# A change to a kernel

A Trainium2 kernel in Tile. Each change is traced through the code before it is run; then its result is given, and at the end why.

## The inputs

From the reference program:

~~~python
D_MODEL = 1024
BATCH = 1
SEQ = 512
DEPTH = 2
N_MIXERS = 2
N_A = (DEPTH + 1) // 2
N_B = DEPTH // 2
D_RNN = D_MODEL
LRU_BLOCKS = 16
LRU_BW = D_RNN // LRU_BLOCKS
LRU_CONV = 4
LRU_C = 8.0
RWKV_N = 64
RWKV_H = D_MODEL // RWKV_N
R_DECAY = 64
R_AAA = 64
R_GATE = 160
GN_EPS = 64e-5
D_FF = 3 * D_MODEL
FFN_CONV = 3
RMS_EPS = 1e-6
kernel_name = 'hybrid_rglru_rwkv7_convffn'
_drawn_inputs = setup_inputs
def setup_inputs(seed: int = 0) -> dict:
    key = jax.random.key(seed)
    ks = iter(jax.random.split(key, 48))
    f32 = jnp.float32
    nrm = lambda shape, scale: jax.random.normal(next(ks), shape, f32) * scale
    uni = lambda shape, lo, hi: jax.random.uniform(next(ks), shape, f32, lo, hi)
    d = D_MODEL
    u_a = uni((N_A, D_RNN), 0.9, 0.999)
    a_init = u_a ** (1.0 / LRU_C)
    return {
        'x': nrm((BATCH, SEQ, d), 1.0),
        'lru_norm': 1.0 + nrm((N_A, d), 0.02),
        'lru_w_in': nrm((N_A, d, 2 * D_RNN), d ** -0.5),
        'lru_b_in': nrm((N_A, 2 * D_RNN), 0.01),
        'lru_conv_w': nrm((N_A, LRU_CONV, D_RNN), LRU_CONV ** -0.5),
        'lru_conv_b': nrm((N_A, D_RNN), 0.01),
        'lru_gate_w': nrm((N_A, 2, LRU_BLOCKS, LRU_BW, LRU_BW), LRU_BW ** -0.5),
        'lru_gate_b': nrm((N_A, 2, LRU_BLOCKS, LRU_BW), 0.01),
        'lru_lambda': jnp.log(a_init) - jnp.log1p(-a_init),
        'lru_w_out': nrm((N_A, D_RNN, d), D_RNN ** -0.5),
        'lru_b_out': nrm((N_A, d), 0.01),
        'rwkv_norm': 1.0 + nrm((N_B, d), 0.02),
        'rwkv_mix': uni((N_B, 6, d), 0.0, 1.0),
        'rwkv_w_rkv': nrm((N_B, 3, d, d), d ** -0.5),
        'rwkv_w0': uni((N_B, d), -5.0, -1.0),
        'rwkv_w1': nrm((N_B, d, R_DECAY), d ** -0.5),
        'rwkv_w2': nrm((N_B, R_DECAY, d), 0.1 * R_DECAY ** -0.5),
        'rwkv_a0': nrm((N_B, d), 0.1),
        'rwkv_a1': nrm((N_B, d, R_AAA), d ** -0.5),
        'rwkv_a2': nrm((N_B, R_AAA, d), 0.1 * R_AAA ** -0.5),
        'rwkv_g1': nrm((N_B, d, R_GATE), d ** -0.5),
        'rwkv_g2': nrm((N_B, R_GATE, d), R_GATE ** -0.5),
        'rwkv_k_k': 0.85 + nrm((N_B, d), 0.05),
        'rwkv_k_a': 1.0 + nrm((N_B, d), 0.05),
        'rwkv_r_k': nrm((N_B, RWKV_H, RWKV_N), 0.1),
        'rwkv_ln_w': 1.0 + nrm((N_B, d), 0.02),
        'rwkv_ln_b': nrm((N_B, d), 0.01),
        'rwkv_w_out': nrm((N_B, d, d), d ** -0.5),
        'ffn_norm': 1.0 + nrm((DEPTH, d), 0.02),
        'ffn_w_up': nrm((DEPTH, d, 2 * D_FF), d ** -0.5),
        'ffn_conv_w': nrm((DEPTH, FFN_CONV, D_FF), FFN_CONV ** -0.5),
        'ffn_conv_b': nrm((DEPTH, D_FF), 0.01),
        'ffn_w_down': nrm((DEPTH, D_FF, d), D_FF ** -0.5),
        'final_norm': 1.0 + nrm((d,), 0.02),
    }
def setup_inputs(seed=0):
    import zlib
    import numpy as np
    out = dict(_drawn_inputs(seed))
    spreads = {}
    factors = {'lru_norm': 3.71,
     'lru_gate_b': 8.0,
     'lru_b_out': 16.467,
     'rwkv_norm': 3.418,
     'rwkv_w1': 8.0,
     'rwkv_w2': 8.0,
     'rwkv_a0': 2.97,
     'rwkv_a1': 3.14,
     'rwkv_a2': 3.123,
     'rwkv_k_k': 3.48,
     'rwkv_ln_w': 50.344,
     'rwkv_ln_b': 64.0,
     'ffn_conv_b': 28.751,
     'final_norm': 8.036,
     'ffn_norm': 8.0}
    for name, (base, spread) in spreads.items():
        noise = np.random.default_rng([zlib.crc32(name.encode()), seed]).standard_normal(out[name].shape)
        drawn = base * np.exp(spread * noise) if base else spread * noise
        out[name] = __import__('jax').numpy.asarray(drawn.astype(out[name].dtype))
    for name, factor in factors.items():
        out[name] = (out[name] * factor).astype(out[name].dtype)
    return out
~~~

## The kernel

This version passes the check below. Parts that the changes do not touch are left out, as marked.

~~~python
from contextlib import ExitStack
import concourse.bass as bass
import concourse.tile as tile
from concourse import mybir
from concourse.masks import make_identity
F32 = mybir.dt.float32
F32R = mybir.dt.float32r
AF = mybir.ActivationFunctionType
ALU = mybir.AluOpType
AX = mybir.AxisListType
PSUM = bass.MemoryType.PSUM
DRAM = bass.MemoryType.DRAM
NOSYNC = mybir.DependencyInfo(mybir.DependencyClass.NoSync, mybir.DependencyReason.DATA)
P = 128
D = 1024
T = 512
KB = D // P
DFF = 3072
FB = DFF // P
C = 64
NC = T // C
EPS = 1e-6
GN_EPS = 64e-5
DECAY_C = 0.6065306597126334
N4 = 21
WARM = 17
HALVES = (3, 5, 7, 9, 11)
PARAMS = [
    [("lru_b_in", 16), ("lru_conv_w", 32), ("lru_conv_b", 8),
     ("lru_gate_b", 16), ("lru_lambda", 8), ("lru_b_out", 8),
     ("rwkv_norm", 8), ("rwkv_w0", 8), ("rwkv_a0", 8), ("rwkv_k_k", 8), ("lru_norm", 8)],
    [("rwkv_mix", 48), ("rwkv_k_a", 8), ("rwkv_r_k", 8), ("rwkv_ln_w", 8),
# ... lines 33 to 37 left out
    def full(name, lead, groups):
        for g in groups:
            for k in range(0, 8, 2):
                yield name, lead, k * P, g * 512, 2
# ... lines 42 to 59 left out
class Kernel:
    def __init__(self, ctx, tc, I, out):
        self.ctx, self.tc, self.nc, self.I, self.out = ctx, tc, tc.nc, I, out
    def mm3(self, ps, w, x, start, stop, more=False):
        wh, wl = w
        xh, xl = x
        mm = lambda *a, **kw: self.nc.tensor.matmul(ps, *a, skip_group_check=more, **kw)
        mm(wh, xh, start=start, stop=False)
        mm(wh, xl, start=False, stop=False)
        mm(wl, xh, start=False, stop=stop)
    def push(self, task, lane=0):
        self.tasks[lane].append(task)
    def background(self, n, lane=0):
        tasks = self.tasks[lane]
        self.due[lane] += n
        while self.due[lane] >= 1:
            self.due[lane] -= 1
            while tasks and next(tasks[0], None) is None:
                tasks.pop(0)
    def need(self, what):
        while what not in self.done:
            self.background(1)
    def drain(self):
        for lane, tasks in enumerate(self.tasks):
            while tasks:
                self.background(1, lane)
        self.due = [0, 0, 0]
    def bank(self, name="ps"):
        return self.psum.tile([P, 512], F32, tag="bank", name=name, bufs=8)
    def b4(self, dt, shape, name):
        return self.xsp.tile([P] + list(shape), dt, tag="b4", name=name, bufs=N4)
    def pair(self, name):
        t = self.b4(F32R, (2, T), name)
        return t[:, 0], t[:, 1]
    def split(self, src, hi, lo, dve=False, pin=False):
        put = (self.nc.vector.tensor_copy if dve else self.nc.scalar.copy)(hi, src)
        if pin:
            self.tc.keep_in_program_order(put)
        self.pin(put)
        self.pin(self.nc.vector.tensor_tensor(lo, src, hi.bitcast(F32), ALU.subtract))
    def pin(self, ins):
        return self.tc.keep_in_program_order(ins) if self.starting else ins
    def plan_weights(self):
        I = self.I
# ... lines 104 to 106 left out
        def piece(w, r0, c0, k):
            return I["weights"][index[w + (r0, c0, k)]].rearrange("p (k c) -> p k c", k=k)
        def add(w, r0, c0, k=2):
            plan.append((piece(w, r0, c0, k), k, False, None))
        def full(w, groups, rows=8):
            for g in groups:
                for k in range(0, rows, 2):
                    add(w, k * P, g * 512)
        def ffn(l):
            up, dn = ("ffn_w_up", (l,)), ("ffn_w_down", (l,))
            def gu(six):
                for n in range(2 * six, 2 * six + 2):
                    self.quads.append(len(plan))
                    a = lambda i, j: piece(up, j * 512, (1 - i) * DFF + n * 256, 4)
                    if n in HALVES:
                        for first, more in (((0, 0), None), ((1, 1), (1, 0)), ((0, 1), None), ((1, 0), (0, 0)), ((1, 1), None)):
                            plan.append((a(*first), 4, True, more and a(*more)))
                    else:
                        for i, j in ((1, 0), (0, 0), (1, 1), (0, 1)):
                            plan.append((a(i, j), 4, False, None))
                self.quads.append(len(plan))
            def dd(row, n):
                for g in range(2):
                    for k in range(0, n, 2):
                        add(dn, row + k * P, g * 512)
# ... lines 132 to 152 left out
    def weights_load(self, upto):
        while self.n_load < min(upto, len(self.plan)):
# ... lines 155 to 159 left out
            else:
                for j in range(k):
                    self.nc.sync.dma_start(raw[:, j], src[:, j])
                    if j == 0:
                        self.nc.sync.dma_start(self.pv[:, 0:P], self.I["params"][:, 0:P])
            if more is not None:
                self.nc.gpsimd.dma_start(raw, more, accum_op=ALU.add)
            self.loaded[i] = raw
            self.n_load += 1
    def weights_split(self, upto, pin=False, between=None):
        while self.n_split < min(upto, len(self.plan)):
            i = self.n_split
# ... lines 172 to 179 left out
            for j in range(k) if i == 0 else [slice(0, k)]:
                self.split(raw[:, j], hi[:, j], lo[:, j], dve=i == 0 and j == 0, pin=pin)
                if j == 0:
                    between()
            self.splitted[i] = (hi, lo)
            self.n_split += 1
    def next_weights(self, ahead=2):
        while self.plan[self.n_used][2]:
            self.n_used += 1
        i = self.n_used
        self.weights_load(i + 3)
        self.weights_split(i + ahead)
        self.n_used += 1
        return self.splitted.pop(i)
    def project_gen(self, xs, evac, nob=4, kb=8, kc=2, join=2, early=None, x0=0, ahead=2):
        pss = [self.bank(f"acc{o}") for o in range(nob)]
        n = kb // kc
        for cs in [[c] for c in range(n - join)] + [list(range(max(n - join, 0), n))]:
            first = early and cs[0] == 0
            ws = [self.next_weights(1 if first else ahead) for _ in cs]
            if first:
                (wh, wl), = ws
                for part, (w, x) in enumerate(((wh, xs[0][0]), (wl, xs[0][0]), (wh, xs[0][1]))):
                    for o in range(nob):
                        ins = self.nc.tensor.matmul(pss[o], w[:, 0, o * P : (o + 1) * P], x, start=part == 0, stop=False)
                        self.tc.keep_in_program_order(ins)
                early()
                self.weights_split(2, pin=True)
            for o in range(nob):
                for c, (wh, wl) in zip(cs, ws):
                    for k in range(1 if first else 0, kc):
# ... lines 211 to 213 left out
                        if k % 2:
# ... lines 215 to 218 left out
                            yield c + 1 if last else c if half else 0
    def project(self, *args, after=None, rate=2, rate1=0, **kw):
        for c in self.project_gen(*args, **kw):
            self.background(rate)
            self.background(rate1, 1)
            if c and after:
                after(c - 1)
    def setup(self):
        self.tasks, self.due, self.done, self.starting = ([], [], []), [0, 0, 0], set(), True
        nc, tc, ctx = self.nc, self.tc, self.ctx
        self.const = ctx.enter_context(tc.tile_pool(name="const", bufs=1))
        self.psum = ctx.enter_context(tc.tile_pool(name="psum", bufs=1, space=PSUM))
        self.xsp = ctx.enter_context(tc.tile_pool(name="xsp", bufs=1))
        dram = ctx.enter_context(tc.tile_pool(name="dram", bufs=1, space=DRAM))
        self.xd = dram.tile([P, KB, T], F32, name="xd")
        self.tgd = dram.tile([160, T], F32, name="tgd")
        c = self.const
        self.x = c.tile([P, KB, T], F32, tag="x", name="x", bufs=1)
        c.tile([P, 24], F32, name="pad")
        self.ident = c.tile([P, P], F32, name="ident")
        make_identity(nc, self.ident)
        self.inv_d = c.tile([P, 1], F32, name="inv_d")
        nc.vector.memset(self.inv_d, 1.0 / D)
        self.mhalf = c.tile([P, 1], F32, name="mhalf")
        nc.scalar.mul(self.mhalf, self.inv_d, -0.5 * D)
        self.pv = c.tile([P, 4 * P], F32, name="pv")
# ... lines 245 to 250 left out
    def params_rest(self):
        nc = self.nc
        self.om = self.const.tile([P, 48], F32, name="om")
        self.oka = self.const.tile([P, 8], F32, name="oka")
        self.nkk = self.const.tile([P, 8], F32, name="nkk")
        pin = self.tc.keep_in_program_order
        pin(nc.vector.tensor_scalar(self.om, self.vec("rwkv_mix", 0, 48), -1.0, 1.0, ALU.mult, ALU.add))
        pin(nc.vector.tensor_scalar(self.oka, self.vec("rwkv_k_a", 0, 8), -1.0, 1.0, ALU.mult, ALU.add))
        pin(nc.vector.tensor_scalar(self.nkk, self.vec("rwkv_k_k", 0, 8), -1.0, None, ALU.mult))
        yield 1
    def vec(self, name, i, n=1):
        c = self.col[name] + i
        return self.pv[:, c : c + n]
    def norm_begin(self):
        self.sqacc = self.xsp.tile([P, T], F32, tag="sq", name="sqacc", bufs=3)
    def scaled_block(self, cb, gain, room=None):
        nc = self.nc
        xb = self.x[:, cb, :]
        hi, lo = room or self.pair(f"xs{cb}")
        self.pin(nc.scalar.mul(hi, xb, gain))
        self.pin(nc.vector.scalar_tensor_tensor(lo, xb, gain, hi.bitcast(F32), ALU.mult, ALU.subtract))
        return hi, lo
    def norm_block(self, cb, gain, room=None):
        x = self.scaled_block(cb, gain, room)
        self.squares(cb)
        return x
    def squares(self, cb):
        nc, xb = self.nc, self.x[:, cb, :]
        if cb == 0:
            self.pin(nc.scalar.activation(self.sqacc, xb, AF.Square))
        else:
            sq = self.xsp.tile([P, T], F32, tag="sq", name="sq", bufs=3)
            self.pin(nc.scalar.activation(sq, xb, AF.Square))
            self.pin(nc.vector.tensor_tensor(self.sqacc, self.sqacc, sq, ALU.add))
    def norm_end(self, rbs):
        nc = self.nc
        ps = self.bank("ssq")
        for b in range(4):
            nc.tensor.matmul(ps[:, b : b + 1], self.sqacc[:, b * P : (b + 1) * P], self.inv_d, start=True, stop=True)
        ms = self.xsp.tile([P, 4], F32, tag="ms", name="ms", bufs=2)
        self.pin(nc.vector.tensor_scalar(ms, ps[:, :4], EPS, None, ALU.add))
        yield from self.inverse_root(ms, rbs)
    def inverse_root(self, ms, rbs):
        nc = self.nc
        rs = self.rs = self.xsp.tile([P, 4], F32, tag="rs", name="rs", bufs=2)
        nc.gpsimd.tensor_tensor(rs, ms, self.mhalf.to_broadcast([P, 4]), ALU.pow)
        yield 1
        pb = self.bank("rbc")
        for b in range(4):
            nc.tensor.matmul(pb[:, b * P : (b + 1) * P], rs[:, b : b + 1].to_broadcast([P, P]), self.ident, start=True, stop=True)
        rb = self.xsp.tile([P, T], F32, tag="sq", name="rb", bufs=3)
        nc.scalar.copy(rb, pb)
        rbs.append(rb)
        yield 1
# ... lines 305 to 319 left out
        def block(cb):
            xs.append(self.scaled_block(cb, self.vec("lru_norm", cb)))
        return xs, block
    def lru(self):
        nc, tc, I = self.nc, self.tc, self.I
        xs, block = self.load_x()
        with tc.tile_pool(name="lru", bufs=1) as pool:
            def t(tag, bufs, dt=F32, n=T):
                return pool.tile([P, n], dt, tag=tag, name=tag, bufs=bufs)
            self.weights_split(1, between=lambda: block(0))
            def blocks():
                for cb in range(2, KB):
                    block(cb)
                    yield 1
                for cb in range(KB):
                    self.squares(cb)
                    yield 1
                self.done.add("squares")
            pool.tile([P, 56], F32, name="pad")
            gh = pool.tile([P, 8, P], F32R, name="gh")
            gl = pool.tile([P, 8, P], F32R, name="gl")
            nsp, sp, hsp, cb2, nb, gbi = (pool.tile([P, 8], F32, name=n) for n in ("nsp8", "sp8", "hsp8", "cb2", "nb", "gbi"))
            half = lambda e: slice(e * 64, e * 64 + 64)
            inorder = {}
            def behind(name, ins):
                if name in inorder:
                    tc.add_manual_dep(ins.ins, inorder[name].ins.name, NOSYNC, reason="tables")
                return ins
            def gate_weights():
                lam = self.vec("lru_lambda", 0, 8)
                y, s, s2 = (pool.tile([P, 8], F32, name=n) for n in ("spy", "sps", "sps2"))
                self.pin(nc.scalar.activation(y, lam, AF.Abs))
                nc.scalar.activation(y, y, AF.Exp, scale=-1.0)
                nc.vector.tensor_scalar(s, y, 2.0, None, ALU.add)
                nc.vector.reciprocal(s, s)
                nc.vector.tensor_tensor(s, s, y, ALU.mult)
                nc.vector.tensor_tensor(s2, s, s, ALU.mult)
                nc.vector.tensor_scalar(sp, s2, 1.0 / 17, None, ALU.mult)
                yield 1
                for j in range(7, 0, -1):
                    nc.vector.scalar_tensor_tensor(sp, sp, 1.0 / (2 * j + 1), s2, ALU.add, ALU.mult)
                nc.vector.tensor_scalar(sp, sp, 1.0, None, ALU.add)
                yield 1
                nc.vector.tensor_tensor(sp, sp, s, ALU.mult)
                nc.vector.tensor_scalar(sp, sp, 16.0, None, ALU.mult)
                nc.vector.tensor_scalar(s, lam, -8.0, 0.0, ALU.mult, ALU.max)
                nc.vector.tensor_tensor(sp, sp, s, ALU.add)
                nc.vector.tensor_scalar(nsp, sp, -1.0, None, ALU.mult)
                nc.vector.tensor_scalar(hsp, sp, 0.5, None, ALU.mult)
                bu = self.vec("lru_b_in", 8, 8)
                self.pin(nc.vector.tensor_tensor(cb2, self.vec("lru_conv_w", 0, 8), self.vec("lru_conv_w", 8, 8), ALU.add))
                for j in range(2, 4):
                    nc.vector.tensor_tensor(cb2, cb2, self.vec("lru_conv_w", 8 * j, 8), ALU.add)
                nc.vector.tensor_tensor(cb2, cb2, bu, ALU.mult)
                nc.vector.tensor_tensor(cb2, cb2, self.vec("lru_conv_b", 0, 8), ALU.add)
                self.pin(nc.vector.tensor_scalar(nb, bu, -1.0, None, ALU.mult))
                yield 1
                for e in range(2):
                    self.pin(nc.scalar.copy(gbi[half(1 - e)], self.vec("lru_gate_b", 8, 8)[half(e)]))
                yield from self.params_rest()
                self.starting = False
                graw = self.b4(F32, (8, P), "graw")
                nc.sync.dma_start(graw, I["gates"])
                yield 1
                yield 1
                self.split(graw, gh, gl)
                yield 1
            st, us, rbs = {}, {}, []
            root = self.norm_end(rbs)
            held = []
            def taken(o, ps):
                held.append((o, ps))
                if o == 0:
                    self.need("squares")
                    next(root)
                elif o == 2:
                    next(root)
                while rbs and held:
                    take(*held.pop(0))
            def take(b, ps):
                u = us[b] = t("u", 4, n=T + 3)
                nc.vector.tensor_copy(u[:, 0:3], nb[:, b : b + 1].to_broadcast([P, 3]))
                nc.vector.tensor_tensor(u[:, 3:], ps, rbs[0], ALU.mult)
            def gates(b):
                u = us.pop(b)
                xr = t("xr", 3)
                cw = lambda j: self.vec("lru_conv_w", j * 8 + b)
                nc.vector.tensor_scalar(xr, u[:, 0:T], cw(0), cb2[:, b : b + 1], ALU.mult, ALU.add)
                for j in range(1, 4):
                    nc.vector.scalar_tensor_tensor(xr, u[:, j : j + T], cw(j), xr, ALU.mult, ALU.add)
                yield 1
                xh, xl = t("xrs", 4, F32R), t("xrs", 4, F32R)
                self.split(xr, xh, xl)
                yield 1
# ... lines 414 to 429 left out
            def recur(bs):
                for b in bs:
                    inorder["sqrt"] = behind("th", nc.scalar.activation(st[b][2], st[b][2], AF.Sqrt))
                    nc.vector.tensor_tensor(st[b][1], st[b][1], st[b][2], ALU.mult)
                    yield 1
                for b in bs:
                    r, i, th = st[b]
                    last = behind("sqrt", nc.scalar.activation(r, r, AF.Exp, scale=nsp[:, b : b + 1]))
                    nc.vector.scalar_tensor_tensor(i, r, 1.0, i, ALU.add, ALU.mult)
                    nc.vector.tensor_tensor_scan(i, r, i, 0.0, ALU.mult, ALU.add)
                    yield 1
                inorder["exp"] = last
            outs = {}
            yn = {}
            def branch(b, ps):
                yn[b] = t("yn", 4)
                nc.vector.tensor_tensor(yn[b], ps, rbs[0], ALU.mult)
            def gated(bs):
                for b in bs:
                    behind("exp", nc.scalar.activation(yn[b], yn[b], AF.Gelu_apprx_tanh, bias=self.vec("lru_b_in", b)))
                    yield 1
                for b in bs:
                    hs = st[b][1]
                    nc.vector.tensor_tensor(hs, hs, yn[b], ALU.mult)
                    if b % 2:
                        oh, ol = self.pair("out")
                    else:
                        ox = pool.tile([P, 2, T], F32R, tag="out", name="out", bufs=4)
                        oh, ol = ox[:, 0], ox[:, 1]
                    self.split(hs, oh, ol)
                    outs[b] = (oh, ol)
                    yield 1
            self.push(blocks())
            self.push(gate_weights())
            for g in range(2):
                self.project(xs, (lambda o, ps: take(4 + o, ps)) if g else taken, rate=1.2, join=2 if g else 1, early=None if g else lambda: block(1))
                for b in (0, 1, 2, 3) if g == 0 else (4, 5):
                    self.push(gates(b))
            self.push(recur(range(4)))
            for b in (6, 7):
                self.push(gates(b))
            self.push(recur(range(4, 8)))
            for g in range(2):
                self.project(xs, lambda o, ps: branch(g * 4 + o, ps), rate=1.9)
                self.push(gated(range(g * 4, g * 4 + 4)))
            xs2 = {}
            self.norm_begin()
            def fin(b, ps):
                xb = self.x[:, b, :]
                nc.vector.scalar_tensor_tensor(xb, ps, self.vec("lru_b_out", b), xb, ALU.add, ALU.add)
                xs2[b] = self.norm_block(b, self.vec("ffn_norm", b))
            for g in range(2):
                self.project(outs, lambda o, ps: fin(g * 4 + o, ps), rate=1.7)
        return xs2
    def ffn(self, l, xs, finish, after=None):
        nc, tc = self.nc, self.tc
        last = l == 1
        with tc.tile_pool(name=f"ffn{l}", bufs=1) as pool:
            def t(tag, bufs, dt=F32, n=T):
                return pool.tile([P, n], dt, tag=tag, name=tag, bufs=bufs)
            rbs, norm = [], []
            gpads = [pool.tile([P, 2, T + 2], F32, name=f"gpad{i}") for i in range(2)]
            for u in gpads:
                nc.vector.memset(u[:, :, 0:2], 0.0)
            late = []
            xtok = None
            if last:
                xtok = pool.tile([P, 4, D], F32, name="xtok")
            def by_tokens():
                for b in range(4):
                    for h in range(2):
                        ps = self.bank("xtk")
                        for j in range(4):
                            nc.tensor.transpose(ps[:, j * P : (j + 1) * P], self.x[:, h * 4 + j, b * P : (b + 1) * P], self.ident)
                        nc.scalar.copy(xtok[:, b, h * 512 : (h + 1) * 512], ps)
                        yield 1
            def start(c):
                if c == 0:
                    norm.append(self.norm_end(rbs))
                    next(norm[0])
                elif c == 1:
                    next(norm[0])
                    if last:
                        self.push(by_tokens())
            H = T // 2
            two = lambda ps: ps.rearrange("p (e t) -> p e t", e=2)
            sums = [pool.tile([P, 2, 4, H], F32R, tag="xt", name="xt", bufs=4) for _ in range(4)]
            gain = lambda b: self.vec("ffn_norm", l * 8 + b)
            def operands():
                n1, t2, t3, t4 = sums
                def parts(t, k, f):
                    nc.scalar.copy(t[:, 0, k], f)
                    nc.vector.tensor_tensor(t[:, 1, k], f, t[:, 0, k].bitcast(F32), ALU.subtract)
                stt = nc.vector.scalar_tensor_tensor
                minus = pool.tile([P, 4], F32, name="minus")
                nc.vector.tensor_scalar(minus, self.vec("ffn_norm", l * 8 + 4, 4), -1.0, None, ALU.mult)
                for k in range(4):
                    x1, x2 = self.x[:, k, :], self.x[:, 4 + k, :]
# ... lines 528 to 543 left out
            def hidden(n):
                if last and n // 2 % 2:
                    if n == 2:
                        self.drain()
                    if n % 2 == 0:
                        self.xhid = self.const.tile([P, 2, 2, 2, T], F32R, tag="x", name="hid", bufs=1)
                    return self.xhid[:, n % 2]
                if n == 0:
                    pool.tile([P, 16], F32, name="pad")
                return pool.tile([P, 2, 2, T], F32R, tag="hid", name="hid", bufs=2 if last else 4)
            rb = lambda u, v: rbs[0][:, u:v].unsqueeze(1).to_broadcast([P, 2, v - u])
            tt, stt = nc.vector.tensor_tensor, nc.vector.scalar_tensor_tensor
            class Pair:
                def __init__(pair, n):
                    pair.n, pair.gp = n, gpads[n % 2]
                    pair.w, pair.bank, pair.s = {}, {}, {}
                def gate(pair, e):
                    if not e:
                        pair.ge = pool.tile([P, 2, T], F32, tag="ge", name="ge", bufs=2)
                    fb = 2 * pair.n + e
                    cv = t("cv", 2)
                    cw = lambda j: self.vec(f"ffn_conv_w{l}", j * FB + fb)
                    nc.scalar.activation(cv, pair.gp[:, e, 0:T], AF.Identity, bias=self.vec(f"ffn_conv_b{l}", fb), scale=cw(0))
                    for j in range(1, 3):
                        nc.vector.scalar_tensor_tensor(cv, pair.gp[:, e, j : j + T], cw(j), cv, ALU.mult, ALU.add)
                    nc.scalar.activation(pair.ge[:, e], cv, AF.Gelu_apprx_tanh)
                def room(pair):
                    pair.hid = hidden(pair.n)
                    hids.extend((pair.hid[:, e, 0], pair.hid[:, e, 1]) for e in range(2))
            class Whole(Pair):
                order = (("G0", "U0", "G1", "U1"), ())
                def weights(pair, p):
                    pass
# ... lines 577 to 661 left out
            def ahead(j):
                while made[0] < min(j, len(seq)):
                    n, p = seq[made[0]]
                    if n not in pairs:
                        pairs[n] = kind(n)(n)
                    pairs[n].weights(p)
                    made[0] += 1
# ... lines 669 to 684 left out
            def down(n, b0, blocks, between, then):
                final = n == 11
                pieces = blocks // 2
                for g in range(2):
                    if last:
                        pss = [self.bank(f"acc{o}") for o in range(4)]
                        end = final and g == 1
                        for cs in [range(pieces)] if g else [(i,) for i in range(pieces)]:
# ... lines 693 to 695 left out
                            for b in range(4):
                                s = slice(b * P, (b + 1) * P)
                                for m in (slice(0, 256), slice(256, 512)) if end and b == 3 else (slice(0, 512),):
                                    ps = (self.bank("acc4") if m.start else pss[b])[:, m]
                                    for c, (wh, wl) in zip(cs, ws):
                                        for k in range(2):
                                            kk = c * 2 + k
                                            hh, hl = hids[b0 + kk]
                                            nc.tensor.matmul(ps, hh[:, s], wh[:, k, m], start=kk == 0, stop=False)
                                            nc.tensor.matmul(ps, hl[:, s], wh[:, k, m], start=False, stop=False)
                                            nc.tensor.matmul(ps, hh[:, s], wl[:, k, m], start=False, stop=kk == blocks - 1)
                                    if cs[-1] == pieces - 1:
                                        m = slice(g * 512 + m.start, g * 512 + m.stop)
# ... lines 709 to 716 left out
                        def ev(o, ps):
                            b = g * 4 + o
                            xb = self.x[:, b, :]
                            nc.vector.tensor_tensor(xb, xb, ps, ALU.add)
                            if final:
                                finish(b, room)
                        def hook(c):
                            if not g and c == 0:
                                between()
                            elif not g and c == pieces - 1:
                                then()
                        self.project(hids, ev, kb=blocks, join=2 if g else 1, rate=0.5 if final else 2, after=hook, x0=b0)
            rooms = []
            def room(b):
                if b % 2 == 0:
                    rooms.append(pool.tile([P, 2, 2, T], F32R, tag="xt", name="hx", bufs=4))
                return rooms[-1][:, b % 2, 0], rooms[-1][:, b % 2, 1]
            for n in range(3, 12, 2):
                products((n, 7))
                if n == 11 and not last:
                    self.norm_begin()
                    self.push(self.lora_weights())
                down(n, 2 * n - 6, 4 if n < 11 else 8, lambda: products((n, 4)), lambda: ahead(at[0] + 2))
            if not last:
# ... lines 741 to 744 left out
        def scaled(t, raw, vec, i, n):
            v = vec[:, i * 8 : i * 8 + 8].unsqueeze(2).to_broadcast([P, KB, n])
            nc.vector.tensor_tensor(t, raw, v, ALU.mult)
# ... lines 748 to 778 left out
    def rwkv(self):
        nc, tc = self.nc, self.tc
        x = self.x
        with tc.tile_pool(name="rbig", bufs=1) as big:
            big.tile([P, 32], F32, name="pad")
            PC = big.tile([P, KB, NC], F32, name="PC")
            selk = big.tile([P, KB, 32], F32, name="selk")
            early = [big.tile([P, 2, 2, T], F32R, tag=f"LT{i}", name=f"early{i}", bufs=1) for i in range(2)]
            again = lambda name, *shape, dt=F32: big.tile([P] + list(shape), dt, tag=name, name=name, bufs=1)
            self.LT, self.big = lambda i: again(f"LT{i}", 32, C), big
            with tc.tile_pool(name="rl", bufs=1) as pool:
                AR, BK = ([again(f"{part}{i}", 4, 4, 4 * C) for i in range(2)] for part in ("AR", "BK"))
                mk, mr = self.rwkv_lora_k(pool, AR, BK, early)
            LTs = {}
            with tc.tile_pool(name="rk", bufs=1) as pool:
                mv = self.rwkv_krv(pool, mk, mr, AR, BK, PC, selk, LTs)
            with tc.tile_pool(name="rch", bufs=1) as pool:
                return self.rwkv_chunks(pool, mv, AR, BK, PC, selk, LTs, again)
    def mix(self, i, cb, at=None, late=False, dve=(False, False)):
        nc, h = self.nc, self.x
        mt = self.xsp.tile([P, T], F32, tag="sq", name="mt", bufs=3)
        v = self.om[:, i * 8 + cb : i * 8 + cb + 1]
        if dve[0]:
            nc.vector.tensor_scalar(mt, h[:, cb, :], v, None, ALU.mult)
        else:
            m = nc.scalar.mul(mt, h[:, cb, :], v)
# ... lines 805 to 810 left out
    def mixes(self, i, out):
        for cb in range(len(out), KB):
            out.append(self.mix(i, cb, late=True, dve=(False, True) if i == 0 else (True, False)))
            yield 1
    @staticmethod
    def inner(t, b):
        return t[b // 4][:, b % 4, :, C : 3 * C].rearrange("p c (q t) -> p c q t", t=C)
    @staticmethod
    def outer(t, b):
        return t[b // 4][:, b % 4].rearrange("p c (q t) -> p c q t", t=C)[:, :, 0::3, :]
    @staticmethod
    def bytok(t):
        return t.rearrange("p (c q t) -> p c q t", q=2, t=C)
    def rwkv_lora(self, xs):
        nc = self.nc
        self.drain()
        L = self.lora
# ... lines 828 to 831 left out
        def first(*keys):
            for key in keys:
                ps[key] = self.bank("l" + key)
            for cb in range(KB):
                for key in keys:
                    self.mm3(ps[key], w(key, cb), xs[cb], cb == 0, cb == KB - 1)
                if cb in (2, 3) and not rbs:
                    next(norm)
        def first_g2():
            ps["g2"] = self.bank("lg2")
            for cb in range(KB):
                xh, xl = xs[cb]
                nc.tensor.matmul(ps["g2"], L["g2"][:, cb].rearrange("p e n -> p (e n)"), xh, start=cb == 0, stop=cb == KB - 1)
            for cb in range(KB):
                nc.tensor.matmul(ps["g2"][0:64], L["g2"][:, cb, 0], xs[cb][1], start=False, stop=cb == KB - 1, skip_group_check=True)
        def mixes(n):
            for cb in range(len(self.mk), n):
                nc.vector.scalar_tensor_tensor(self.x[:, cb, :], self.x[:, cb, :], self.vec("rwkv_norm", cb), rbs[0], ALU.mult, ALU.mult)
                self.mk.append(self.mix(1, cb))
# ... lines 851 to 857 left out
    def rwkv_lora_k(self, pool, AR, BK, early):
        nc, I = self.nc, self.I
        (ps, rb), mk = self.first, self.mk
        def shifted(cur, old, name):
            f = pool.tile([P, T], F32, tag="lf", name=name, bufs=2)
            g = pool.tile([P, T + 1], F32, tag="lo", name=name, bufs=1)
            nc.vector.memset(g[:, 0:1], 0.0)
            nc.vector.tensor_tensor(g[:, 1:], old, rb, ALU.mult)
            nc.vector.tensor_tensor(f, cur, rb, ALU.mult)
            nc.vector.tensor_tensor(f, f, g[:, 0:T], ALU.add)
            return f
        tw, ta = pool.tile([P, T], F32R, name="tw"), pool.tile([P, T], F32R, name="ta")
# ... lines 870 to 877 left out
        def gate():
# ... lines 879 to 882 left out
            f2 = pool.tile([P, T], F32, tag="lf", name="lf2", bufs=2)[0:64]
            f3 = pool.tile([P, T + 1], F32, tag="lo", name="lf3", bufs=1)[0:32]
# ... lines 885 to 893 left out
        def second():
            keep = pool.tile([P, 2, C], F32, name="keep")
# ... lines 896 to 909 left out
            for b in range(KB):
                s = slice(b * P, (b + 1) * P)
                pw, pa = self.bank("l2w"), self.bank("l2a")
                for ps, (hi, lo), x in ((pw, ws[0], tw), (pa, ws[1], ta)):
                    nc.tensor.matmul(ps, hi[:, s], x, start=True, stop=False)
                    nc.tensor.matmul(ps, lo[:, s], x, start=False, stop=True)
                yield 1
                sg = pool.tile([P, T], F32, tag="sg", name="sg", bufs=2)
# ... lines 918 to 922 left out
                if b == 1:
                    yield from gate()
        self.push(second())
        mr = []
        def rest():
            for cb in range(4):
                v = early[cb // 2]
                mr.append(self.mix(0, cb, (v[:, cb % 2, 0], v[:, cb % 2, 1]), dve=(False, True)))
                yield 1
        self.push(rest())
        self.project(mk, lambda o, ps: nc.scalar.copy(self.outer(BK, o), self.bytok(ps)), rate=1.9)
        self.drain()
        return mk, mr
    def rwkv_krv(self, pool, mk, mr, AR, BK, PC, selk, LTs):
        nc = self.nc
        def t(tag, bufs):
            return pool.tile([P, T], F32, tag=tag, name=tag, bufs=bufs)
        sel = pool.tile([P, 4, 40], F32, name="sel")
        n8 = pool.tile([P, 4, 40], F32, name="n8")
# ... lines 942 to 952 left out
        def selection():
            psb = self.bank("back")
            for j in range(4):
                nc.tensor.transpose(psb[0:40, j * P : (j + 1) * P], sel[:, j, :], self.ident)
            backs.append(self.b4(F32R, (4 * P,), "back")[0:40])
            nc.scalar.copy(backs[0], psb[0:40, :])
        ppads = [pool.tile([P, NC, C + 1], F32, name=f"ppad{i}") for i in range(2)]
# ... lines 960 to 962 left out
        def prepare(g):
# ... lines 964 to 998 left out
            pv = pt.rearrange("p (c j w) -> p c j w", c=4, w=32)[:, :, :, 0:2]
            nc.vector.tensor_scalar(n8[:, :, 0:8].rearrange("p c (j e) -> p c j e", e=2), pv, 1e-24, None, ALU.max)
            for part in (32, 0):
                nc.vector.reciprocal(n8[:, :, part : part + 8], n8[:, :, 0:8])
# ... lines 1003 to 1020 left out
        def ev_r(b, ps):
            self.need(("r", b))
            rr = self.outer(AR, b)
            nc.vector.tensor_tensor(rr, bytok(ps), rr, ALU.mult)
        def trail(i, out, counts):
            gen = self.mixes(i, out)
            return lambda c: [next(gen, None) for _ in range(counts[c])]
        self.push(prepare(0))
        mv = []
        self.project(mk, lambda o, ps: nc.scalar.copy(self.outer(BK, 4 + o), bytok(ps)), after=trail(0, mr, (0, 0, 2, 2)), rate=1.2, ahead=3)
        self.push(prepare(1))
        self.push(self.solve(0, AR, BK, LTs), 1)
        self.project(mr, lambda o, ps: ev_r(o, ps), rate=0.4, rate1=1.2)
        self.project(mr, lambda o, ps: ev_r(4 + o, ps), after=trail(2, mv, (4, 2, 2, 2)), rate=1.3, rate1=0.9)
# ... lines 1035 to 1037 left out
    def project_tokens(self, xs, evac):
        nc = self.nc
        pss = [self.bank(f"acc{o}").rearrange("p (e n) -> p e n", e=2) for o in range(2)]
        for c in range(2):
            wh, wl = self.next_weights()
            for b in range(4):
                s = slice(b * P, (b + 1) * P)
                ps = pss[b // 2][:, b % 2, :]
                for k in range(4):
                    kk = c * 4 + k
                    hh, hl = xs[kk]
                    nc.tensor.matmul(ps, hh[:, s], wh[:, k, :], start=kk + b % 2 == 0, stop=False)
                    nc.tensor.matmul(ps, hl[:, s], wh[:, k, :], start=False, stop=False)
                    nc.tensor.matmul(ps, hh[:, s], wl[:, k, :], start=False, stop=kk == 7 and b % 2 == 1)
                    if k % 2:
                        if kk == 7 and b % 2:
                            evac(b // 2, pss[b // 2])
                        yield 1
    def solve(self, H, AR, BK, LTs):
# ... lines 1057 to 1060 left out
        O = self.b4(F32, (32, 32), "O")
        if H:
            v = self.big.tile([P, 2, 32, 32], F32, tag="LT1", name="DA", bufs=1)
# ... lines 1064 to 1085 left out
        if not H:
            A = self.b4(F32, (32, 32), "A")
        nc.vector.transpose(A, D0.rearrange("p u t -> p t u"))
        tmp = D0.rearrange("p u t -> p (u t)")
        X = self.b4(F32, (32, 32), "X")
# ... lines 1091 to 1099 left out
        LT = LTs[H] = self.LT(H)
# ... lines 1101 to 1134 left out
    def rwkv_chunks(self, pool, mv, AR, BK, PC, selk, LTs, again):
        nc, tc, I = self.nc, self.tc, self.I
        V = self.x.rearrange("p k t -> p (k t)").rearrange("p (c n) -> p c n", c=4)
        half = lambda i: slice(i * 64, i * 64 + 64)
        rts = pool.tile([P, 4, C], F32, name="rts")
        e1 = pool.tile([P, 2, 2, C], F32, name="e1")
        decay = pool.tile([P, KB, 2, NC], F32, name="decay")
# ... lines 1142 to 1146 left out
        masks = pool.tile([P, 3, 2, C], F32, name="masks")
# ... lines 1148 to 1156 left out
        bons = [pool.tile([P, 4, 8], F32, name=f"bon{i}") for i in range(2)]
        def tokens(g):
            n = g * 256
            return self.project_tokens(mv, lambda e, ps: nc.scalar.copy(V[:, 2 * e : 2 * e + 2, n : n + 256], ps))
        def load_lnw(H):
            t = pool.tile([P, 8, C], F32, tag="lnw", name="lnw", bufs=1)
            nc.sync.dma_start(t.rearrange("p b i -> p (b i)"), I["rwkv_ln_w"][0, H * 512 : H * 512 + 512].unsqueeze(0).to_broadcast([P, 512]))
            lnws.append(t)
        def groups(n):
            out = []
            for g in range(2):
                m = n - g
                if 0 <= m < 2 * NC:
                    H, c = m // NC, m % NC
                    out.append((g, slice(2 * g, 2 * g + 2), H, c, c // 2, c % 2))
            return out
        def prep_begin(n):
            W, tu = self.b4(F32, (2, 4, P), "W"), self.b4(F32, (2, 4 * P), "tu")
            sets[n] = (W, *(tu[:, i].rearrange("p (i t) -> p i t", t=P) for i in range(2)))
            for g, bs, H, c, c2, q in groups(n):
                if c == 0:
                    nc.gpsimd.memset(tu[half(1 - q), 1, bs.start * P : bs.stop * P], 0.0)
        def prep_s(n):
            gs = groups(n)
            W = sets[n][0]
# ... lines 1182 to 1212 left out
        def fill(i):
            for lane in range(3):
                self.background(self.fills[lane][i], lane)
        def step(n, between):
# ... lines 1217 to 1240 left out
            for i, h, (g, bs, H, c, c2, q) in live:
                kh, bh = half(q), half(1 - q)
                if c:
                    nc.tensor.matmul(pd[kh, i, h], self.ident[bh, bh], uv[bh, 2 * g + i, half(h)], start=i + h == 0, stop=False,
                                     tile_position=(64 - q * 64, q * 64))
            pu, py = by_head(self.bank("pu")), by_head(self.bank("py"))
            for i, h, (g, bs, H, c, c2, q) in heads:
# ... lines 1248 to 1250 left out
                r = rts[bh, b] if h == q else AR[H][bh, b, c2, q * P + q * C : q * P + q * C + C]
                tc.keep_in_program_order(nc.tensor.matmul(py[kh, i, h], r, uv[bh, b, half(h)], start=i + h == 0, stop=False,
                                                          tile_position=(64 - q * 64, q * 64)))
            for g, bs, H, c, c2, q in gs:
# ... lines 1255 to 1273 left out
            for g, bs, H, c, c2, q in gs:
                if g == 0 and q == 0:
                    ytok[H, c2] = pool.tile([P, 4, P], F32, tag="ytok", name="ytok", bufs=3)
# ... lines 1277 to 1279 left out
        def tail(H, c2):
            y = ytok[H, c2].rearrange("p b (h i) -> p (b h) i", h=2)
            wide = lambda ap: ap.unsqueeze(2).to_broadcast([P, 8, C])
            sm = lambda name: self.xsp.tile([P, 8, C], F32, tag="sq", name=name, bufs=3)
            mu, var = (pool.tile([P, 8], F32, tag=k, name=k, bufs=2) for k in ("mu", "var"))
# ... lines 1285 to 1311 left out
        def bonus(H):
# ... lines 1313 to 1326 left out
            bt = self.xsp.tile([P, T], F32, tag="sq", name="bt", bufs=3)
# ... lines 1328 to 1334 left out
            yield 1
        def gate_weights():
            tg, tg2, w, w2 = (self.b4(F32, (n,), "g2raw") for n in (T, T, D, D))
            nc.sync.dma_start(tg, self.tgd[0:P, :])
            nc.sync.dma_start(w, I["rwkv_g2"][0, 0:P])
            for e in range(3):
                r = slice(e * 32, e * 32 + 32)
                nc.sync.dma_start(tg2[r], self.tgd[P:160, :])
                nc.sync.dma_start(w2[r], I["rwkv_g2"][0, P:160])
            for _ in range(6):
                yield 1
            tgs = self.pair("tgs")
            self.split(tg, *tgs)
            yield 1
            ts, ws = self.b4(F32R, (T,), "tgs2")[0:96], self.b4(F32R, (D,), "g2s")[0:96]
            for t, raw, r in ((ts, tg2, slice(32, 64)), (ws, w2, slice(64, 96))):
                nc.scalar.copy(t, raw[0:96])
                nc.vector.tensor_tensor(t[r], raw[r], t[r].bitcast(F32), ALU.subtract)
            yield 1
            wp = self.b4(F32R, (D,), "g2h"), self.b4(F32R, (D,), "g2l")
            self.split(w, *wp)
            g2.extend([tgs, ts, wp, ws])
            yield 1
        def gate_mm(b):
            tgs, ts, (ah, al), ws = g2
            s = slice(b * P, (b + 1) * P)
            ps = self.bank("pgt")
            self.mm3(ps, (ah[:, s], al[:, s]), tgs, True, False)
            nc.tensor.matmul(ps, ws[:, s], ts, start=False, stop=True)
            return ps
        def gate_mul(b, ps):
            yb = self.xsp.tile([P, T], F32, tag="sq", name="yg", bufs=3)
            nc.vector.tensor_tensor(yb.rearrange("p (c t) -> p c t", c=4), y[:, b], ps.rearrange("p (c t) -> p c t", c=4), ALU.mult)
            if b % 4 == 0:
                yv.append(again(f"BK{b // 4}", 4, 2, T, dt=F32R))
            ys[b] = yv[-1][:, b % 4, 0], yv[-1][:, b % 4, 1]
            self.split(yb, *ys[b])
        def first_half():
            for b in range(4):
                gate_mul(b, gate_mm(b))
                yield 1
            nc.sync.dma_start(xr, self.xd)
            xs = [ys[b] for b in range(4)]
            def ev(b, ps):
                nc.vector.tensor_tensor(xr[:, b, :], xr[:, b, :], ps, ALU.add)
            for g in range(4):
                yield from self.project_gen(xs, lambda o, ps: ev(g * 2 + o, ps), 2, 4, 4)
        N = 2 * NC
# ... lines 1383 to 1405 left out
        def trail():
            for t in list(tails):
                if next(t) == 2:
                    tails.remove(t)
# ... lines 1410 to 1435 left out
        def fin(b, ps):
            nc.vector.tensor_tensor(self.x[:, b, :], xr[:, b, :], ps, ALU.add)
            xs[b] = self.norm_block(b, self.vec("ffn_norm", 8 + b))
# ... lines 1439 to 1442 left out
    def run(self):
# ... lines 1444 to 1448 left out
        def spill(b, room):
            nc.sync.dma_start(self.xd[:, b, :], self.x[:, b, :])
            hs.append(self.norm_block(b, self.vec("rwkv_norm", b), room(b)))
# ... lines 1452 to 1454 left out
        def finish(b, n, xt, pool):
            if not fgs:
                fgs.append(pool.tile([P, 2, D], F32, tag="xt", name="fg", bufs=4)[:, 0])
                nc.gpsimd.dma_start(fgs[0], self.I["final_norm"].unsqueeze(0).to_broadcast([P, D]))
                fgs.append(pool.tile([P, 4, 6], F32, name="fss"))
# ... lines 1460 to 1462 left out
            sq = self.xsp.tile([P, T], F32, tag="sq", name="fsq", bufs=3)
# ... lines 1464 to 1484 left out
def hybrid_kernel(tc, I, out):
    with ExitStack() as ctx:
        Kernel(ctx, tc, I, out).run()
_INS = ["rwkv_w2", "rwkv_a2", "rwkv_g2", "rwkv_ln_w", "final_norm"]
# ... lines 1489 to 1512 left out
def kernel(**inputs):
# ... lines 1514 to 1518 left out
    for name, a in layouts(inputs).items():
        a = _np.ascontiguousarray(a)
        arrays[f"in_{name}_dram"] = a
        aps[name] = nc.dram_tensor(f"in_{name}_dram", a.shape, mybir.dt.from_np(a.dtype), kind="ExternalInput").ap()
    out = nc.dram_tensor("out_0_dram", (1, T, D), F32, kind="ExternalOutput").ap()
# ... lines 1524 to 1528 left out
~~~

## The check

Each version is built for the chip and then run in the instruction-level simulator with its race detector on. The run must end, and the outputs must be finite and agree with the reference within bounds. A version can fail by a data race, a semaphore race, a deadlock, NaN or inf, wrong values, a read of memory that it has not written, or a refusal by the build. The simulator fills memory that was never written with NaN and refuses most reads of bytes that still belong to an earlier tile. Tile gives a tile its slot at its first write; tiles of one tag take their slots in the order in which the code first writes them, while other ready work may be reordered; a deadlock over slots is found when the kernel is built. The race detector takes semaphore waits and drains, with what follows from them, as order. Queue order serves between TensorE's matmuls and transposes, except in the row-tile case below; on another engine it does not order a compute instruction's write after an earlier compute instruction's read, whatever the distance. It also counts as data races, when nothing orders them, two engines on one PSUM bank and 32-partition quadrant, reads included; two matmuls from different row tiles of one tiling mode into one bank and quadrant; and two Pool instructions in which different Q7 cores both read or both write the same 16 partitions, the cores being counted from each operand's start partition. A wait on an engine's compute instruction covers its earlier compute instructions. Most reads of SBUF or PSUM bytes last written under another tensor's name are refused, padding included.

## Change 1, to the kernel above

~~~diff
--- before.py
+++ after.py
@@ -346,11 +346,12 @@
                     tc.add_manual_dep(ins.ins, inorder[name].ins.name, NOSYNC, reason="tables")
                 return ins
             def gate_weights():
-                lam = self.vec("lru_lambda", 0, 8)
+                lam, bu = self.vec("lru_lambda", 0, 8), self.vec("lru_b_in", 8, 8)
+                self.pin(nc.vector.tensor_scalar(nb, bu, -1.0, None, ALU.mult))
                 y, s, s2 = (pool.tile([P, 8], F32, name=n) for n in ("spy", "sps", "sps2"))
                 self.pin(nc.scalar.activation(y, lam, AF.Abs))
                 nc.scalar.activation(y, y, AF.Exp, scale=-1.0)
-                nc.vector.tensor_scalar(s, y, 2.0, None, ALU.add)
+                self.pin(nc.vector.tensor_scalar(s, y, 2.0, None, ALU.add))
                 nc.vector.reciprocal(s, s)
                 nc.vector.tensor_tensor(s, s, y, ALU.mult)
                 nc.vector.tensor_tensor(s2, s, s, ALU.mult)
@@ -366,23 +367,21 @@
                 nc.vector.tensor_tensor(sp, sp, s, ALU.add)
                 nc.vector.tensor_scalar(nsp, sp, -1.0, None, ALU.mult)
                 nc.vector.tensor_scalar(hsp, sp, 0.5, None, ALU.mult)
-                bu = self.vec("lru_b_in", 8, 8)
                 self.pin(nc.vector.tensor_tensor(cb2, self.vec("lru_conv_w", 0, 8), self.vec("lru_conv_w", 8, 8), ALU.add))
                 for j in range(2, 4):
                     nc.vector.tensor_tensor(cb2, cb2, self.vec("lru_conv_w", 8 * j, 8), ALU.add)
                 nc.vector.tensor_tensor(cb2, cb2, bu, ALU.mult)
                 nc.vector.tensor_tensor(cb2, cb2, self.vec("lru_conv_b", 0, 8), ALU.add)
-                self.pin(nc.vector.tensor_scalar(nb, bu, -1.0, None, ALU.mult))
                 yield 1
                 for e in range(2):
                     self.pin(nc.scalar.copy(gbi[half(1 - e)], self.vec("lru_gate_b", 8, 8)[half(e)]))
                 yield from self.params_rest()
-                self.starting = False
                 graw = self.b4(F32, (8, P), "graw")
                 nc.sync.dma_start(graw, I["gates"])
                 yield 1
                 yield 1
                 self.split(graw, gh, gl)
+                self.starting = False
                 yield 1
             st, us, rbs = {}, {}, []
             root = self.norm_end(rbs)
@@ -392,6 +391,7 @@
                 if o == 0:
                     self.need("squares")
                     next(root)
+                    self.push(gate_weights())
                 elif o == 2:
                     next(root)
                 while rbs and held:
@@ -460,7 +460,6 @@
                     outs[b] = (oh, ol)
                     yield 1
             self.push(blocks())
-            self.push(gate_weights())
             for g in range(2):
                 self.project(xs, (lambda o, ps: take(4 + o, ps)) if g else taken, rate=1.2, join=2 if g else 1, early=None if g else lambda: block(1))
                 for b in (0, 1, 2, 3) if g == 0 else (4, 5):
~~~

### Trace

1. Hunks in order.
- Hunk 1: `bu` is taken beside `lam`; the write of `nb` moves to the top of `gate_weights` and stays pinned; the first write of `s` becomes pinned.
- Hunk 2: the old `bu` and `nb` lines go; `self.starting = False` moves from before `graw` to after `self.split(graw, gh, gl)`.
- Hunk 3: `taken` pushes `gate_weights()` at o == 0, after `next(root)`.
- Hunk 4: the push after `blocks()` goes.
- Tags touched include `nb`, `spy`, `sps`, `graw` (b4), and indirectly the `u` slots. No shape changes.

2. Is `nb` emitted before `take` reads it? `take(0)` runs only with `rbs` filled, so after the second `next(root)` at o == 2. In project g = 0, join=1 and kc=2 give 4 chunks of 4 yields. Before o = 0's evacuation there are 12 yields, so 14.4 credits and 14 steps. `blocks()` has 6 + 8 yields, so `need("squares")` runs one step: the generator adds "squares", returns and is popped, and the lane is empty with about 0.4 due. Then the push comes. The yields after o = 0 and o = 1 each spend one step, and the first runs `gate_weights` through the write of `nb`. o = 2 evacuates later. The read `nb[:, b : b + 1]` follows its writer in program order, under the same tile name.

3. Could the lane be empty in a way that makes `need` spin? `while what not in self.done` ends on the step that adds the name, which is in `blocks()`, still pushed first. `gate_weights` is not needed for it. The loop ends.

4. Are `bu` and `lam` loaded? PARAMS[0] sums to 16+32+8+16+8+8+8+8+8+8+8 = 128 columns, the range of `self.pv[:, 0:P]`, loaded in `weights_load`. `scaled_block` already reads `lru_norm` from it. The later `cb2` line uses `bu` from the same generator, so the name is bound. Closed.

5. Step schedule afterwards. Credits 0.4: o0 one step (0.6), o1 one (0.8), o2 two (about 0), o3 one (0.2). Five steps of `gate_weights` are emitted by the end of g = 0, which reaches the `graw` DMA. The previous order had one more. Then `gates(0..3)` are pushed behind it in lane 0, so `gh`, `gl`, `gbi`, `nsp`, `hsp`, `cb2` are written in program order before any gate reads them. `recur` and the rest come later still.

6. `u` has 4 slots. Does `take(4)` in g = 1 find one? With join=2, 9 yields precede its evacuation: 0.2 + 10.8, about 11 steps. Two finish `gate_weights`, about nine go to gates. `gates(0)` reads `u` only in its first step, so slot 0's readers are emitted. For `take(7)` about 16 gate steps are available, so `gates(3)`'s first step is in time if a gate has up to five steps. Lines 414 to 429 are left out, so the count is unknown; but `take` is unpinned, and a late gate would merely make it wait.

7. Longer pinning. `starting` falls at step 7, two yields into g = 1, so g = 1's first `next_weights` may emit pinned ACT copies and DVE subtractions. Can these cycle with slots? Pins follow program order on each engine. The weights' earlier users (matmuls and splits) are earlier in program order, the state in which g = 0's splits were pinned too. The slot lines of `weights_split` are left out, yet their trace order does not change here.

8. The pinned `s` on VectorE waits for the unpinned Exp on ScalarE, which needs only Abs, itself pinned after the squares. Abs needs `lam` and nothing from `s`. The later pinned ScalarE copies of `gate_weights` read `pv` and, for `graw`, its DMA. None needs a VectorE result that follows `s` except by data in program order. No edge returns.

9. PSUM: g = 0 takes four acc banks plus `ssq` and `rbc`, and g = 1 four more, 10 against 8. The release of the first ones needs `take`, thus `nb` and `rb`. `ms` is pinned before `nb`; `nb` needs only `pv`; the pow on GpSimd needs `ms`. The earlier `nb` even shortens this chain, as it no longer sits behind the `cb2` work.

10. Engine rules: `nb` and `s` keep their operands, all SBUF. No wait is removed by hand; the dependences are tracked from the accesses. The split of `graw` keeps its single b4 slot, one step later.

11. Weighing. No value changes, and every reader still follows its writer. The riskiest access is `take(0)`'s read of `nb`, closed by the yield after o = 0, whose `background(rate)` runs the first step of `gate_weights`. What remains is a slot deadlock through pins interacting with unseen lines, unlikely as every added edge agrees with program order. The forecast is a pass.

Verdict before the run: it passes the check (chance of passing: 84 in 100).

### Result

The version passed the check.

## Why change 1 passed

A near version read memory that it had not written, or went out of bounds:

~~~text
RuntimeError: Attempt to read data for sbuf tensor nb_134 (id: 25) accessed memory that's uninitialized
~~~

From that version to this one:

~~~diff
--- before.py
+++ after.py
@@ -347,5 +347,6 @@
                 return ins
             def gate_weights():
-                lam = self.vec("lru_lambda", 0, 8)
+                lam, bu = self.vec("lru_lambda", 0, 8), self.vec("lru_b_in", 8, 8)
+                self.pin(nc.vector.tensor_scalar(nb, bu, -1.0, None, ALU.mult))
                 y, s, s2 = (pool.tile([P, 8], F32, name=n) for n in ("spy", "sps", "sps2"))
                 self.pin(nc.scalar.activation(y, lam, AF.Abs))
@@ -367,5 +368,4 @@
                 nc.vector.tensor_scalar(nsp, sp, -1.0, None, ALU.mult)
                 nc.vector.tensor_scalar(hsp, sp, 0.5, None, ALU.mult)
-                bu = self.vec("lru_b_in", 8, 8)
                 self.pin(nc.vector.tensor_tensor(cb2, self.vec("lru_conv_w", 0, 8), self.vec("lru_conv_w", 8, 8), ALU.add))
                 for j in range(2, 4):
@@ -373,5 +373,4 @@
                 nc.vector.tensor_tensor(cb2, cb2, bu, ALU.mult)
                 nc.vector.tensor_tensor(cb2, cb2, self.vec("lru_conv_b", 0, 8), ALU.add)
-                self.pin(nc.vector.tensor_scalar(nb, bu, -1.0, None, ALU.mult))
                 yield 1
                 for e in range(2):
~~~

The place most likely to break is `take(0)`, whose copy reads `nb[:, b : b + 1]`. It runs at o == 2, once the second `next(root)` has filled `rbs`.

In project g = 0 there are 12 yields before o = 0 evacuates, so 14.4 credits and 14 steps, exactly the 14 yields of `blocks()`. `need("squares")` then spends its step finishing that generator with nothing behind it, because `gate_weights` is pushed only afterwards. The yields after o = 0 and o = 1 give two steps (0.4 + 1.2, then 0.6 + 1.2).

The near version wrote `nb` after two `yield 1` lines, in the third segment, so `take(0)` was emitted first: hence the message on `nb_134`. Moving `self.pin(nc.vector.tensor_scalar(nb, bu, -1.0, None, ALU.mult))` to the generator's top puts it in the first segment, ahead of that read.

In the kernel before the change, the step in `need` fell through to the already pushed `gate_weights`, giving three segments by o == 2, exactly enough.

The deciding rule comes from the code and the message: Tile derives dependences from the order of emission, so a read emitted before its write does not wait for it.

On a chip. No chip run of this version is shown, and a pass in the simulator leaves that open.

The trace in hindsight. The forecast was right. Step 2 decided it, with the count of two steps between the push and o == 2. Step 5 is off in one detail: 1.2 is not exact in binary and the credit at o = 2 falls just short of 2, so o = 2 gives one step and o = 3 two; its total of five stands. The recounts agree: 128 parameter columns, 14 steps, five `gate_weights` steps by the end of g = 0, 10 banks against 8.

Step 2 assumes that `evac` precedes the yield, which lies in left-out lines; the near run's message fits that. Step 6 leaves the number of steps in `gates` open, and step 7 leaves the pins and slots open in `weights_split`; the pass settles for this build and simulator that no deadlock follows. Step 2 did not say how narrow the margin was: one segment later than the second would have failed.

To carry over. When a generator's push moves later, count the background steps left before each reader outside it, and check that every value read there is written in a segment already run.
